# A change to a kernel

A Trainium2 kernel in raw Bass. Each change is traced through the code before it is run; then its result is given, and at the end why.

## The inputs

From the reference program:

~~~python
D_MODEL = 2048
BATCH = 1
SEQ = 256
DEPTH = 2
CHUNK = 64
N_LEFT_CHUNKS = 8
BAND = (N_LEFT_CHUNKS + 1) * CHUNK
A_HEADS = 16
A_HEAD_DIM = 64
A_WIDTH = A_HEADS * A_HEAD_DIM
MAX_REL = 128
N_REL = 2 * MAX_REL + 1
S5_WIDTH = D_MODEL // 2
S5_GROUP = 16
S5_GROUPS = S5_WIDTH // S5_GROUP
S5_STATE = 64
DT_MIN = 0.001
DT_MAX = 0.1
C_HEADS = 16
C_HEAD_DIM = 128
C_WIDTH = C_HEADS * C_HEAD_DIM
Q_BLOCK = 128
EVEN_MIX = A_WIDTH + S5_WIDTH
W_IN_EVEN = 3 * A_WIDTH + S5_WIDTH + A_WIDTH + S5_WIDTH
W_IN_ODD = 3 * C_WIDTH + C_WIDTH + C_HEADS
N_EVEN = (DEPTH + 1) // 2
N_ODD = DEPTH // 2
EPS = 1e-6
N_EVEN_2 = (DEPTH + 1) // 2
N_ODD_2 = DEPTH // 2
NORM_EPS = 1e-6
NEG_INF = -1e30
FORCE_SCORE = 1e30
TINY = 1e-30
D_A = D_MODEL
A_DK = 128
A_HEADS_2 = D_A // 128
A_DV = D_A // A_HEADS_2
A_QK = A_HEADS_2 * A_DK
A_CHUNK = 64
D_B = D_MODEL
B_HEADS = 16
B_DH = D_B // B_HEADS
B_KV = 4
B_HPG = B_HEADS // B_KV
B_KVW = B_KV * B_DH
CMP_LEN = 32
CMP_STRIDE = 16
SEL_LEN = 64
def setup_inputs(seed=0):
    out = dict(first_inputs(seed))
    for name, value in second_inputs(seed + 1).items():
        if name != "x":
            out[name + "_2"] = value
    return out
def setup_inputs(seed=0):
    import zlib
    import numpy as np
    out = dict(_drawn_inputs(seed))
    spreads = {}
    factors = {'norm_even_g': 3.808,
     's5_lambda_re': 64.0,
     's5_lambda_im': 33.88,
     's5_log_dt': 34.128,
     's5_b_re': 47.48,
     's5_b_im': 48.336,
     's5_c_re': 47.368,
     's5_c_im': 48.808,
     'w_glu': 3.265,
     'b_glu': 33.26,
     'norm_odd_g': 8.0}
    for name, (base, spread) in spreads.items():
        noise = np.random.default_rng([zlib.crc32(name.encode()), seed]).standard_normal(out[name].shape)
        drawn = base * np.exp(spread * noise) if base else spread * noise
        out[name] = __import__('jax').numpy.asarray(drawn.astype(out[name].dtype))
    for name, factor in factors.items():
        out[name] = (out[name] * factor).astype(out[name].dtype)
    return out
~~~

## The kernel

This version passes the check below. Parts that the changes do not touch are left out, as marked.

~~~python
from contextlib import ExitStack
import math
import numpy as np
import concourse.bass as bass
from concourse import mybir
F32 = mybir.dt.float32
U32 = mybir.dt.uint32
ALU = mybir.AluOpType
ACT = mybir.ActivationFunctionType
AX_X = mybir.AxisListType.X
P = 128
T = 256
D = 2048
KT = D // P
HALF = P
RING = 7
SLOTS = 12
TILES = 16
SLOT = TILES * P
# ... lines 20 to 26 stand in the diff
HPG = 4
NCMP = 15
N_BLOCKS = GROUPS * NCMP
EARLY_TILES = 7
FIRST_LATE = 18
# ... lines 32 to 72 left out
class Steps:
# ... lines 74 to 82 left out
    def enter(self, i, per):
        self.base, self.n, self.i, self.per = self.base + self.n, 0, i, per
# ... lines 85 to 87 left out
class Load:
    def __init__(self, slot, src, width, freed, others=0):
        self.slot, self.src, self.width, self.freed, self.others = slot, src, width, freed, others
class Phase:
    def __init__(self, turns, units, loads, scratch=()):
        self.turns, self.units, self.loads, self.scratch = turns, units, loads, scratch
class Fast:
    def __init__(self, ph, pairs, kh, first, one_set=False, offset=0, between=0):
        self.ph, self.pairs, self.kh, self.first, self.one_set = ph, pairs, kh, first, one_set
        self.offset, self.between = offset, between
    def unit(self, q, n):
        return self.offset + (7 + self.between) * q + n
    def number(self, i, q):
        return self.first + len(self.pairs) * i + q
    def bank(self, q):
        return 0 if self.one_set else 3 * q
# ... lines 104 to 131 left out
def program(nc, a, out):
    with ExitStack() as ctx:
        def sb(name, shape, dt=F32):
            return ctx.enter_context(nc.sbuf_tensor(name, shape, dt))
# ... lines 136 to 140 left out
        psum = ctx.enter_context(nc.psum_tensor("psum", [P, 8, 512], F32))
        bank = [psum[:, n, :] for n in range(8)]
        ring = sb("ring", [P, RING, SLOT])
# ... lines 144 to 155 left out
        ssq = sb("ssq", [P, T])
        rstd = sb("rstd", [P, T])
        sq = sb("sq", [P, 2, T])
        unused = sb("unused", [P, 1])
# ... lines 160 to 166 stand in the diff
        vN = sb("vN", [P, T])
        vN2 = sb("vN2", [P, T])
        prob = sb("prob", [P, 2, 384])
        probT = sb("probT", [P, 2, 384])
# ... lines 171 to 175 left out
        gate = sb("gate", [P, T])
        gz = sb("gz", [P, T])
# ... lines 178 to 188 left out
        w6 = sb("w6", [P, 2, 2, T])
        small = score[:, 1, 0:T]
        picked = score[:, 0, :].rearrange("p (l b t) -> p l b t", l=NEAR, b=2)
        summed = score[:, 1, T:T + 2 * TB].rearrange("p (b t) -> p b t", b=2)
# ... lines 193 to 202 stand in the diff
        pairs4 = ((0, 1, None), (2, 3, None))
        out1 = Phase(4, 14, four("w_out1", (0, 1, 2, 3)), (5, 6))
        forget = Phase(1, 1, [Load(7, tiles("w_forget", 0), KT * HEADS, 1)])
        odd1 = Phase(TWO_HEADS, 28, [Load(n % 4, tiles("w_odd1", n), SLOT, 7 * (n // 2) + 6 + n % 2) for n in range(8)],
                     (5, 6))
        out2 = Phase(4, 14, four("w_out2", (0, 1, 2, 3)), (5, 6))
        hgrn = Phase(HEADS, 14, [Load((0, 1, 2, 4)[n], tiles("w_hgrn", n), SLOT, (6, 7, 13, 14)[n]) for n in range(4)],
                     (3,))
        gates = Phase(1, 0, [Load(10, tiles("w_gates", 0), KT * 3 * HEADS + P - 3 * HEADS, 0)])
        cmp_in = Phase(1, 28, [Load((5, 6, 0, 1, 2, 4, 6, 5)[n], tiles("w_cmp_in", n), SLOT, 7 * (n // 2) + 6 + n % 2)
                               for n in range(8)])
        cmp_w1 = Phase(1, 4, [Load((3, 4, 2, 6)[n], tiles("w_cmp1", (0, 2, 1, 3)[n]), SLOT, 2 * (n // 2) + 2)
                              for n in range(4)] + [Load(9, tiles("w_cmp2", 0), 2 * P, 4)])
        nsa = Phase(GROUPS, 42, [Load(n % 4, tiles("w_nsa", n), SLOT, 7 * (n // 2) + 6 + n % 2) for n in range(12)],
                    (5, 6))
        out3 = Phase(8, 14, four("w_out3", (0, 1, 2, 3)), (5, 6, 8, 9))
        rg = Phase(RGB, 14, [Load(n, tiles("w_rg", n), SLOT, (6, 7, 13, 14)[n]) for n in range(4)] +
                   [Load(7, tiles("w_rgg", 0), 8 * P, 11)])
        first, rest = four("w_out4", (0, 1, 2, 3)), [Load(8 + n, tiles("w_out4b", n), 8 * P, 7 * n + 7)
                                                     for n in range(2)]
        out4 = Phase(4, 14, [first[0], first[1], rest[0], first[2], first[3], rest[1]])
        phases = plan([even1, glu, out1, forget, odd1, out2, hgrn, gates, cmp_in, cmp_w1, nsa, out3,
                       rg, out4])
        cmp_w1.loads[0].free0 = cmp_in.base + 1
        fast1, fast2 = Fast(out1, pairs4, 8, 0), Fast(out2, pairs4, 8, 40)
        fast_h = Fast(hgrn, pairs4, 8, 48, True)
        fast_nsa = Fast(nsa, tuple((2 * n, 2 * n + 1, None) for n in range(6)), 8, 48 + 2 * HEADS + GROUPS, True)
        fast_c = Fast(cmp_in, tuple((2 * n, 2 * n + 1, None) for n in range(4)), 8, 48 + 2 * HEADS, True)
        fast_odd = Fast(odd1, tuple((2 * n, 2 * n + 1, None) for n in range(4)), 8, 8, True)
# ... lines 232 to 239 stand in the diff
        ring_flat = ring[:, :, :].rearrange("p s n -> p (s n)")
        def at(slot, c0, c1):
            if slot == 11:
                return mix_flat[:, 8 * T + c0:8 * T + c1]
# ... lines 244 to 258 left out
        for f in (fast1, fast_odd, fast2, fast_nsa, fast3):
            f.spare, f.spare_slots = [lower(5), at(5, HALF_SLOT, SLOT), lower(6)], (5, 5, 6)
        fast_h.spare, fast_h.spare_slots = [wides[2][:, 0:HALF_SLOT], wides[2][:, HALF_SLOT:SLOT], lower(3)], (3, 3, 3)
        fast_c.spare, fast_c.spare_slots = [wides[2][:, 0:HALF_SLOT], wides[2][:, HALF_SLOT:SLOT],
                                            wides[0][:, 0:HALF_SLOT]], (3, 3, 3)
        compressed_in = wide_b[:, :, :].rearrange("p (b g) t -> p g b t", g=GROUPS)
        fast_e.spare, fast_e.spare_slots = [lower(5), at(5, HALF_SLOT, SLOT), wides[1][:, HALF_SLOT:SLOT]], (5, 5)
# ... lines 266 to 275 left out
        def pieces(f, q):
            n0, n1, more = f.pairs[q]
            lo, hi = (f.ph.loads[n].slot for n in (n0, n1))
            out = [([lower(lo), at(lo, HALF_SLOT, SLOT), lower(hi), at(hi, HALF_SLOT, SLOT)],
# ... lines 280 to 289 left out
        sums_even = [sums_in(x[:, :, :].rearrange("p k t -> p (k t)"), 8)[:, f] for f in range(4)]
# ... lines 291 to 299 left out
        sums4 = [sums_in(ring_flat[:, 4 * SLOT:4 * SLOT + 40 * P], 10)[:, f] for f in range(4)]
# ... lines 301 to 304 left out
        near_low, near_high, head_gate = qT[:, 0:P], kT, (gate, vN)
# ... lines 306 to 313 left out
        used = ctx.enter_context(nc.semaphore("used"))
# ... lines 315 to 319 left out
        def done(ph, i, unit):
            return ph.base + i * ph.units + unit
# ... lines 322 to 342 left out
        for f in (fast_e, fast1, fast_odd, fast2, fast_h, fast_c, fast_nsa, fast3, fast_rg, fast4):
            f.sums_made = even_sums if f is fast_e else sums_made
        first_read, later_read = signal("first_read"), signal("later_read")
        q_ready, k_ready, v_ready = signal("q_ready"), signal("k_ready"), signal("v_ready")
# ... lines 347 to 354 left out
        za_tanh, za_used, zb_tanh, zb_used = (signal(n) for n in ("za_tanh", "za_used", "zb_tanh", "zb_used"))
# ... lines 356 to 418 left out
        def after(n):
            return n + CREDIT
# ... lines 421 to 437 left out
        def _(sp):
            def fill(ph, ld, i, first):
                if ld.src is None:
                    sp.wait_ge(c_in_ready, after(i))
                    sp.wait_ge(bu_ready, after(4 * i))
                    sp.wait_ge(m_ready, after(2 * i))
                    sp.dma_start(ring[:, ld.slot, 0:512], a["s5_bc"][ds(i, 1)].rearrange("a p n -> (a p) n"))\
                        .then_inc(landed[ld.slot], 16)
                    for e in range(2):
                        rows = a["rel"][ds(2 * i + e, 1)].rearrange("a p n -> (a p) n")
                        sp.dma_start(ring[:, ld.slot, 512 + e * T:768 + e * T], rows)\
                            .then_inc(landed[ld.slot], 16)
                    return
                if first:
                    if ld.free0:
                        sp.wait_ge(used, ld.free0)
                    elif ld.slot == 11:
                        sp.wait_ge(sum_ready, after(1))
                else:
                    back, unit = ld.free_later
                    sp.wait_ge(used, ph.base + (i + back) * ph.units + unit)
                sp.dma_start(at(ld.slot, 0, ld.width), ld.src(i)).then_inc(landed[ld.slot], 16)
            sp.dma_start(par[:, :], a["params"]).then_inc(par_in, 16)
            square_mats = CONSTS["ones"][0] + P
            sp.dma_start(con[:, 0:square_mats], a["consts"][:, 0:square_mats]).then_inc(ones_in, 16)
            for c in range(4):
                sp.dma_start(x[:, 4 * c:4 * c + 4, :], a["xT"][4 * c:4 * c + 4].rearrange("k p t -> p k t"))\
                    .then_inc(x_in[c], 16)
            fill(even1, even1.loads[0], 0, True)
            sp.dma_start(con[:, square_mats:], a["consts"][:, square_mats:]).then_inc(con_in, 16)
            for ph in phases:
                for ld in sorted(ph.loads[1 if ph is even1 else 2 if ph is nsa else 0:],
# ... lines 470 to 472 left out
                        for early in nsa.loads[0:2]:
                            fill(nsa, early, 0, True)
                if ph.turns > 1:
                    with sp.Fori(1, ph.turns) as i:
# ... lines 477 to 483 stand in the diff
                sp.dma_start(out[k:k + n].rearrange("k p t -> p k t"), x[:, k:k + n, :]).then_inc(stored, 16)
            sp.wait_ge(stored, 16 * len(STORES))
        @block.tensor
        def _(pe):
            def product(ph, i, n, dst, k0=0, k1=KT, h_from=None):
                if k0 == 0:
                    wait_load(pe, ph, i, n)
                for k in range(k0, k1):
                    if h_from is not None:
                        pe.wait_ge(h_ready, after(h_from + k + 1))
                    mm = pe.matmul(dst[:, 0:T], tile(ph, n, k), h[:, k, :], start=k == 0, stop=k == KT - 1)
                if k1 == KT:
                    mm.then_inc(used, 1)
# ... lines 497 to 503 left out
            def norm(out_n):
# ... lines 505 to 507 left out
                pe.matmul(bank[7][:, 0:T], ones, sq[:, 1, :], start=False, stop=True).then_inc(sum_ready, 1)
# ... lines 509 to 531 left out
            def block_products(f, i, q, act, sums, sums_needed, late=None, banks_free=(), hooks=(), begun=0,
                               tokens_out=False, last_form=None):
                ph, kh = f.ph, f.kh
                g = f.number(i, q)
# ... lines 536 to 555 left out
                pe.wait_ge(first_read, after(2 * g))
# ... lines 557 to 583 left out
                pe.wait_ge(first_read, after(2 * g + 1))
# ... lines 585 to 595 left out
            def out_proj(f, turns, first, lo, hi, sums, sums_needed, late=None, banks_free=()):
                act = of_mix(lo, hi)
                start = 0 if late is None else 1
                if late is not None:
                    for q in range(2):
                        block_products(f, first, q, act, sums, sums_needed, None if q else late,
                                       () if q else banks_free, (), late[0] if q else 0)
                with pe.Fori(start, turns) as i:
                    for q in range(2):
                        block_products(f, first + i, q, act, sums, sums_needed, None, () if q else banks_free)
# ... lines 606 to 616 left out
            def of_h(half, j, cols):
                return h[:, 8 * half + j, cols]
            misc = ring[:, 6, :]
            def drives(i):
                pe.wait_ge(bu_used, after(4 * i))
                pe.wait_ge(u_ready, after(i + 1))
                wait_load(pe, even1, i, 4)
# ... lines 624 to 641 left out
            def all_reads(f, i, q):
                g = f.number(i, q)
                pe.wait_ge(first_read, after(2 * g + 2))
                pe.wait_ge(later_read, after(5 * g + 5))
            def scores(i):
                all_reads(fast_e, i, 0)
# ... lines 648 to 655 left out
            def turn_head(i, e):
                pe.wait_ge(p_ready, after(2 * i + e + 1))
                turn_probs(bank[HEAD_BANKS[e]], prob[:, e, :]).then_inc(pt_ready, 1)
            def mix_values(i):
                pe.wait_ge(v_ready, after(i + 1))
# ... lines 661 to 666 left out
                    mm = pe.matmul(dst[:, P:T], vN[:, P + 64 * e:P + 64 * e + 64], probT[:, e, T:T + P],
                                   start=False, stop=True)
                mm.then_inc(o_ready, 1)
            def values_and_gates(i):
# ... lines 671 to 685 stand in the diff
                for k in range(k0, k1):
                    mm = pe.matmul(bank[GLU_BANKS[b % 4]][:, 0:T], tile(glu, b // 2, 8 * (b % 2) + k), mix[:, 16 + k, :],
                                   start=k == 0, stop=k == 7)
                if k1 == 8:
                    mm.then_inc(used, 1)
            wait_load(pe, even1, 0, 0)
            unscaled(lambda k: tile(even1, 0, k), bank[0][:, 0:T], raw, 0)
            from_x(even1, 1, bank[1], 6)
            from_x(even1, 2, bank[2], 1)
            drives(0)
            pe.wait_ge(h_ready, after(KT))
            values_and_gates(0)
            with pe.Fori(1, PAIRS) as i:
# ... lines 699 to 709 stand in the diff
            wait_load(pe, glu, 0, 1)
            glu_block(2, 0, 7)
            pe.wait_ge(y_mixed, after(PAIRS))
            for b in range(8):
# ... lines 714 to 724 left out
            def two_heads(i, first):
                s_base = 2 * PAIRS
                def scores():
                    k_pair = fast_odd.number(i, 1)
                    pe.wait_ge(first_read, after(2 * k_pair + 2))
# ... lines 730 to 735 left out
                def mix_values():
                    v_pair = fast_odd.number(i, 2)
                    pe.wait_ge(o_used, after(PAIRS + i))
                    pe.wait_ge(first_read, after(2 * v_pair + 2))
# ... lines 740 to 754 left out
                else:
                    block_products(fast_odd, i, 0, of_h, sums_odd, 12)
                block_products(fast_odd, i, 1, of_h, sums_odd, 12)
                block_products(fast_odd, i, 2, of_h, sums_odd, 12, None, (), ((3, scores),), 0, True)
                block_products(fast_odd, i, 3, of_h, sums_odd, 12, None, (),
# ... lines 760 to 794 left out
            def attend(j):
                v_pair = fast_h.number(j, 1)
                pe.wait_ge(att_ready, after(j + 1))
                pe.wait_ge(first_read, after(2 * v_pair + 2))
# ... lines 799 to 817 left out
            def head(i, first, second=False):
                f_pair = fast_h.number(i, 0)
                if first:
# ... lines 821 to 828 left out
                    pe.wait_ge(first_read, after(2 * f_pair + 2))
# ... lines 830 to 832 left out
                else:
                    j = i - 1
                    block_products(fast_h, i, 0, of_h, sums_h, 48, None, (),
                                   ((3, lambda: pe.wait_ge(block_made, after(i))), (7 if second else 5, lambda: levels(j))),
                                   0, False, (first_pair_form, after(i)))
                    block_products(fast_h, i, 1, of_h, sums_h, 48, None, (),
# ... lines 839 to 860 left out
            pe.wait_ge(first_read, after(2 * fast_nsa.first))
# ... lines 862 to 896 left out
            def all_read(i, q):
                g = fast_nsa.number(i, q)
                pe.wait_ge(first_read, after(2 * g + 2))
# ... lines 900 to 982 left out
        def _(s):
# ... lines 984 to 991 left out
            def norm_pair():
# ... lines 993 to 997 left out
                s.activation(sq[:, 0, :], ssq[:, :], ACT.Abs_reciprocal_sqrt).then_inc(final_guess, 1)
            def keep_raw(block, g, dst):
                s.activation(dst, block, ACT.Copy, scale=g).then_inc(raw_ready, 1)
            def first_reads(f, i, q, dst, added=None, between=None):
                n_pair = f.number(i, q)
                s.wait_ge(used, done(f.ph, i, f.unit(q, 1)))
                s.wait_ge(later_read, after(5 * n_pair - 1))
                s.activation(kept, bank[f.bank(q)][:, 0:P], ACT.Copy).then_inc(first_read, 1)
                if between is not None:
                    between()
                s.wait_ge(used, done(f.ph, i, f.unit(q, 5)))
                if added is not None:
                    s.wait_ge(x_added, after(added))
                s.activation(dst[:, 0, 0:P], bank[f.bank(q)][:, 0:P], ACT.Copy).then_inc(first_read, 1)
            def block_reads(f, turns, first, x_before, tail=None, g=None, x_raw=None, scaled=None,
# ... lines 1013 to 1022 left out
                def turn(n, final, between=None):
                    i = first + n
                    for q in range(2):
                        added = x_before + 2 * i + q
                        first_reads(f, i, q, block_pair, added, None if q else between)
                        if tail is None:
                            continue
                        if final and q:
                            for c in range(2):
# ... lines 1032 to 1039 left out
                                square = s.activation(sq[:, c, :], one(x, k), ACT.Square)
# ... lines 1041 to 1047 left out
                        two = s.activation(sq[:, :, :], x[:, ds(4 * n + 2 * q, 2), :], ACT.Square)
# ... lines 1049 to 1099 left out
            def gelu(i):
                s.wait_ge(y_used, after(i + 1))
                s.activation(gate[:, :], gz[:, :], ACT.Square, scale=math.sqrt(GELU_C)).then_inc(y_squared, 1)
                s.wait_ge(gelu_in, after(i + 1))
                s.activation(sq[:, 1, :], gate[:, :], ACT.Tanh, scale=GELU_S).then_inc(gelu_t, 1)
            def even_turn(i, first, last):
                st.enter(i if first else i - 1, 0 if last else 6)
                s.wait_ge(used, done(even1, i, 1))
# ... lines 1108 to 1110 left out
                if not first:
                    first_reads(fast_e, i, 0, q_and_k, None, lambda: gelu(i - 1))
                if not last:
                    angles(i + 1)
                s.wait_ge(used, done(even1, i, 9))
                s.activation(vN[:, :], bank[0][:, 0:T], ACT.Copy).then_inc(v_ready, 1)
                def softmax():
                    for e in range(2):
                        s.wait_ge(m_ready, after(2 * i + e + 1))
                        exps(score[:, e, :], prob[:, e, :], [nmax[:, e, t:t + 1] for t in range(2)],
                             [psums[:, e, t:t + 1] for t in range(2)], 64 ** -0.5).then_inc(e_ready, 1)
                    for e in range(2):
                        s.wait_ge(r_ready, after(2 * i + e + 1))
# ... lines 1124 to 1141 stand in the diff
            s.wait_ge(con_in, 16)
            s.wait_ge(s5_made, after(1))
            angles(0)
            rotations(0)
# ... lines 1146 to 1150 left out
            for b in range(8):
                s.wait_ge(used, done(glu, 0, b + 1))
                s.wait_ge(glu_mixed, after(b - 1))
                s.activation(sq[:, b % 2, :], bank[GLU_BANKS[b % 4]][:, 0:T], ACT.Tanh, bias=bgh[:, b:b + 1], scale=0.25)\
# ... lines 1155 to 1161 left out
            def two_heads(i, first):
                if not first:
                    first_reads(fast_odd, i, 0, q_two)
                first_reads(fast_odd, i, 1, k_two)
                first_reads(fast_odd, i, 2, v_two)
# ... lines 1167 to 1170 left out
                z_pair = fast_odd.number(i, 3)
                s.wait_ge(used, done(odd1, i, 22))
                s.wait_ge(later_read, after(5 * z_pair - 1))
                s.activation(kept, bank[0][:, 0:P], ACT.Copy).then_inc(first_read, 1)
# ... lines 1175 to 1177 left out
                s.wait_ge(used, done(odd1, i, 26))
                s.activation(z_two[:, 0, 0:P], bank[0][:, 0:P], ACT.Copy).then_inc(first_read, 1)
                s.wait_ge(first_read, after(2 * z_pair + 2))
                s.wait_ge(later_read, after(5 * z_pair + 5))
                s.activation(gate_two, z_two, ACT.Tanh, scale=0.5).then_inc(z_tanh, 1)
# ... lines 1183 to 1188 left out
            def gate_of(j):
                g_pair = fast_h.number(j, 1)
                s.wait_ge(first_read, after(2 * g_pair + 2))
                s.wait_ge(later_read, after(5 * g_pair + 5))
                s.wait_ge(hq_used, after(j + 1))
                s.activation(gate[:, :], value_gate[:, 1, :], ACT.Tanh, scale=0.5).then_inc(hg_tanh, 1)
# ... lines 1195 to 1229 left out
            def query_gate(i):
                s.wait_ge(later_read, after(5 * fast_h.number(i, 0) + 5))
                s.wait_ge(hg_used, after(i))
                s.activation(gate[:, :], fq[:, 1, :], ACT.Tanh, scale=0.5).then_inc(hq_tanh, 1)
# ... lines 1234 to 1245 left out
            def first_head():
                st.enter(0, 1)
# ... lines 1248 to 1250 left out
                s.wait_ge(used, done(hgrn, 0, 8))
                s.activation(value_gate[:, 0, :], bank[0][:, 0:T], ACT.Copy).then_inc(first_read, 2)
                decays_low(0)
                s.wait_ge(used, done(hgrn, 0, 14))
# ... lines 1255 to 1258 left out
            def head(i, second):
                st.enter(0 if second else i - 2, 4)
                first_reads(fast_h, i, 0, fq)
# ... lines 1262 to 1275 left out
                first_reads(fast_h, i, 1, value_gate, None, between)
# ... lines 1277 to 1298 left out
            for n in range(2):
                rows = slice(64 * n, 64 * n + N_BLOCKS)
                s.wait_ge(used, done(cmp_w1, 0, 3 + n))
# ... lines 1302 to 1322 left out
            def gates_of(i, q, heads):
                g = fast_nsa.number(i, q)
                s.wait_ge(first_read, after(2 * g + 2))
                s.wait_ge(later_read, after(5 * g + 5))
                for e in heads:
                    s.wait_ge(z_used, after(g_base + 4 * i + e - 1))
                    s.activation(head_gate[e % 2][:, :], zs[e // 2][:, e % 2, :], ACT.Tanh, scale=0.5).then_inc(z_tanh, 1)
# ... lines 1330 to 1358 left out
            def rg_block(i, first):
                def of(c, name):
                    return cur[:, 8 * c + RG_COLS[name]:8 * c + RG_COLS[name] + 1]
                x_pair, z_pair = fast_rg.number(i, 0), fast_rg.number(i, 1)
                st.enter(0 if first else i - 1, 1)
                if not first:
                    first_reads(fast_rg, i, 0, xpad[:, :, 4:T + 4], None, lambda: root(i - 1))
                    s.wait_ge(used, done(rg, i, 8))
                    s.wait_ge(later_read, after(5 * z_pair - 1))
                    s.activation(kept, bank[3][:, 0:P], ACT.Copy).then_inc(first_read, 1)
# ... lines 1369 to 1377 left out
                if not first:
                    s.wait_ge(used, done(rg, i, 12))
                    s.activation(z_rg[:, 0, 0:P], bank[3][:, 0:P], ACT.Copy).then_inc(first_read, 1)
# ... lines 1381 to 1387 left out
                s.wait_ge(first_read, after(2 * z_pair + 2))
                s.wait_ge(later_read, after(5 * z_pair + 5))
                s.activation(z_gate, z_rg, ACT.Tanh, scale=0.5).then_inc(rgg_tanh, 1)
# ... lines 1391 to 1398 left out
        def _(g):
# ... lines 1400 to 1408 left out
            def turn_inputs(i):
                g.wait_ge(landed[6], even1.loads[4].land0 + i * even1.loads[4].land_per)
# ... lines 1411 to 1495 left out
            g.wait_ge(first_read, after(2 * third + 2))
            g.wait_ge(later_read, after(5 * third + 5))
            g.wait_ge(used, done(cmp_in, 0, 24))
            g.wait_ge(forms_made, after(2 * fast_c.number(0, GROUPS - 1) + 2))
# ... lines 1500 to 1527 left out
        def _(v):
# ... lines 1529 to 1550 left out
            def scale(x_raw, first=None):
                for k, n in ((0, 1), (1, 1), (2, 2), (4, 2), (6, 2), (8, 4), (12, 4)):
                    v.tensor_tensor(h[:, k:k + n, :], x_raw[:, k:k + n, :],
                                    rstd[:, :].unsqueeze(1).to_broadcast([P, n, T]), ALU.mult).then_inc(h_ready, n)
                    if k == 6 and first is not None:
                        v.wait_ge(used, done(first, 0, 1))
# ... lines 1557 to 1572 left out
            def three_forms(f, i, q, first=False):
                for n in f.pairs[q]:
                    if n is not None:
                        v.wait_ge(landed[f.ph.loads[n].slot], f.ph.loads[n].land0 + i * f.ph.loads[n].land_per)
                if not first:
                    v.wait_ge(used, done(f.ph, i, f.unit(q, -4)))
                else:
                    for s in f.spare_slots[0:2]:
                        v.wait_ge(used, f.ph.scratch_free[s])
                for (b11, b21, b12, b22), (t2, t1, t4) in pieces(f, q):
                    st.mark(v.tensor_tensor(t1, b12, b11, ALU.subtract))
                    st.mark(v.tensor_tensor(b12, b12, b22, ALU.subtract))
                st.settle()
                for n, ((b11, b21, b12, b22), (t2, t1, t4)) in enumerate(pieces(f, q)):
                    ins = v.tensor_tensor(t2, b22, t1, ALU.subtract)
                    if n == len(pieces(f, q)) - 1:
                        ins.then_inc(forms_made, 1)
                    else:
                        st.mark(ins)
            def fourth_form(f, i, q, first=False):
                g = f.number(i, q)
                v.wait_ge(forms_made, after(2 * g + 1))
                if len(pieces(f, q)) > 1:
                    st.settle()
                if not first:
                    v.wait_ge(used, done(f.ph, i, f.unit(q, -1)))
                else:
                    for s in f.spare_slots[2:]:
                        v.wait_ge(used, f.ph.scratch_free[s])
                for n, ((b11, b21, b12, b22), (t2, t1, t4)) in enumerate(pieces(f, q)):
                    ins = v.tensor_tensor(t4, b21, t2, ALU.subtract)
                    if n == len(pieces(f, q)) - 1:
                        ins.then_inc(forms_made, 1)
                    else:
                        st.mark(ins)
            def first_sum(f, i, q):
                g = f.number(i, q)
                v.wait_ge(used, done(f.ph, i, f.unit(q, 2)))
                v.wait_ge(first_read, after(2 * g + 1))
                v.wait_ge(later_read, after(5 * g))
                v.tensor_tensor(part_b, bank[f.bank(q) + 1][:, 0:P], kept, ALU.add).then_inc(later_read, 1)
            def two_sums(f, i, q, dst):
                g = f.number(i, q)
                second, third = (bank[f.bank(q) + n][:, 0:P] for n in (1, 2))
                v.wait_ge(used, done(f.ph, i, f.unit(q, 4)))
                v.tensor_tensor(part_c, second, kept, ALU.add).then_inc(later_read, 1)
                v.wait_ge(later_read, after(5 * g + 2))
                v.tensor_tensor(dst[:, 1, P:T], third, part_c, ALU.add).then_inc(later_read, 1)
# ... lines 1621 to 1623 left out
            def fourth_sum(f, i, q, dst):
                v.wait_ge(used, done(f.ph, i, f.unit(q, 6)))
                v.tensor_tensor(dst[:, 0, P:T], bank[f.bank(q) + 1][:, 0:P], kept, ALU.add).then_inc(later_read, 1)
            def fifth_sum(f, i, q, dst):
                v.wait_ge(used, done(f.ph, i, f.unit(q, 7)))
                v.tensor_tensor(dst[:, 1, 0:P], bank[f.bank(q) + 2][:, 0:P], part_b, ALU.add).then_inc(later_read, 1)
            def combine(f, i, q, more, block, tail, between=None, scaled=False, final=False, early=None):
# ... lines 1631 to 1651 left out
                if final:
                    v.wait_ge(first_read, after(2 * g + 2))
# ... lines 1654 to 1670 left out
                v.wait_ge(first_read, after(2 * g + 2))
# ... lines 1672 to 1774 left out
            scale(raw, even1)
# ... lines 1776 to 1811 left out
            def y_sum(i):
                v.wait_ge(y_ready, after(4 * i + 4))
                v.wait_ge(skip_made, after(i + 1))
                v.tensor_tensor(gz[:, :], bank[5][:, T:2 * T], skip[:, :], ALU.add).then_inc(y_used, 1)
            def y_cubed(i):
                v.wait_ge(y_squared, after(i + 1))
                v.wait_ge(y_used, after(i + 1))
                v.scalar_tensor_tensor(gate[:, :], gate[:, :], 1.0, gz[:, :], ALU.add, ALU.mult).then_inc(gelu_in, 1)
            def y_out(i, n):
                v.wait_ge(gelu_t, after(i + 1))
                v.scalar_tensor_tensor(mix[:, n, :].rearrange("p a t -> p (a t)"), sq[:, 1, :], 1.0, gz[:, :], ALU.add,
# ... lines 1823 to 1835 left out
            def even_turn(i, first, last):
                then(v.tensor_copy(cur[:, 0:4], s5[:, 0, ds(4 * i, 4)]))
                if not first:
                    y_sum(i - 1)
                    fourth_form(fast_e, i, 0)
                    y_cubed(i - 1)
                    first_sum(fast_e, i, 0)
                    y_out(i - 1, ds(i + 15, 1))
                drive(i, 0)
                scan(0)
                if not first:
                    two_sums(fast_e, i, 0, q_and_k)
                rotate(i, 0)
                states(i, 1)
# ... lines 1850 to 1878 stand in the diff
                                       gz[:, :], ALU.mult, ALU.mult).then_inc(o_used, 1)
            v.wait_ge(s5_made, after(1))
            phases_of(0)
            for n, (unit, sem, times) in enumerate(((7, first_read, 2), (8, later_read, 5))):
                v.wait_ge(used, done(even1, 0, unit))
                v.tensor_tensor(q_and_k[:, n, :], bank[1 + n][:, 0:T], rstd[:, :], ALU.mult).then_inc(sem, times)
# ... lines 1885 to 1894 stand in the diff
            y_sum(PAIRS - 1)
            y_cubed(PAIRS - 1)
            y_out(PAIRS - 1, slice(PAIRS + 15, PAIRS + 16))
            v.wait_ge(y_mixed, after(PAIRS))
            v.wait_ge(zb_used, after(PAIRS))
            for b in range(8):
                v.wait_ge(glu_t, after(b + 1))
                then(v.scalar_tensor_tensor(w4[:, b % 2, :], sq[:, b % 2, :], 1.0, mix[:, 16 + b, :], ALU.add, ALU.mult))
                v.scalar_tensor_tensor(mix[:, 8 + b, :], w4[:, b % 2, :], 0.125, mix[:, 24 + b, :], ALU.mult, ALU.mult)\
                    .then_inc(glu_mixed, 1)
                if b == 3:
                    three_forms(fast1, 0, 0, True)
                    fourth_form(fast1, 0, 0, True)
# ... lines 1908 to 1917 left out
            v.wait_ge(used, done(forget, 0, 1))
# ... lines 1919 to 1922 left out
            three_forms(fast_odd, 0, 1)
            for e in range(2):
                v.wait_ge(used, done(odd1, 0, 6 + e))
                copied = v.tensor_tensor(q_two[:, e, :], bank[3 + e][:, 0:T], rstd[:, :], ALU.mult)
                copied.then_inc(later_read if e else first_read, 5 if e else 2)
            fourth_form(fast_odd, 0, 1)
# ... lines 1929 to 1934 left out
            def two_heads(i, first, last):
                base = 2 * PAIRS + 2 * i
                if not first:
                    three_sums(fast_odd, i, 0, q_two)
                    three_forms(fast_odd, i, 1)
                    fourth_sum(fast_odd, i, 0, q_two)
                    fifth_sum(fast_odd, i, 0, q_two)
                    fourth_form(fast_odd, i, 1)
                three_sums(fast_odd, i, 1, k_two)
                three_forms(fast_odd, i, 2)
                fourth_sum(fast_odd, i, 1, k_two)
                fifth_sum(fast_odd, i, 1, k_two)
                fourth_form(fast_odd, i, 2)
# ... lines 1948 to 1956 left out
                three_forms(fast_odd, i, 3)
                fourth_sum(fast_odd, i, 2, v_two)
# ... lines 1959 to 1962 left out
                fifth_sum(fast_odd, i, 2, v_two)
                fourth_form(fast_odd, i, 3)
                three_sums(fast_odd, i, 3, z_two)
                if last:
                    three_forms(fast2, 0, 0)
                else:
                    three_forms(fast_odd, i + 1, 0)
                fourth_sum(fast_odd, i, 3, z_two)
                fifth_sum(fast_odd, i, 3, z_two)
                if last:
                    fourth_form(fast2, 0, 0)
                else:
                    fourth_form(fast_odd, i + 1, 0)
# ... lines 1976 to 1986 left out
            with v.Fori(1, TWO_HEADS - 1) as i:
                st.enter(i - 1, 14)
# ... lines 1989 to 1994 left out
            def from_raw(ph, unit, dst, src, sem, times):
                v.wait_ge(used, done(ph, 0, unit))
                v.tensor_tensor(dst, src[:, 0:T], rstd[:, :], ALU.mult).then_inc(sem, times)
            def forget_in(i, raw=False):
                f_pair = fast_h.number(i, 0)
                v.wait_ge(first_read, after(2 * f_pair + 2))
# ... lines 2001 to 2012 left out
            def queries_of(i):
                v.wait_ge(hq_tanh, after(i + 1))
                v.scalar_tensor_tensor(qs, gate[:, :], 1.0, fq[:, 1, :], ALU.add, ALU.mult).then_inc(hq_used, 1)
# ... lines 2016 to 2077 left out
            def two_forms(i, q, first=False):
# ... lines 2079 to 2082 left out
                else:
                    v.wait_ge(used, done(hgrn, i, 7 * q - 4))
# ... lines 2085 to 2091 left out
            def last_form(i):
                v.wait_ge(used, done(hgrn, i, 6))
                (b11, b21, b12, b22), (t2, t1, t4) = pieces(fast_h, 1)[0]
                v.tensor_tensor(t4, b21, t2, ALU.subtract).then_inc(last_form_made, 1)
            def value_block(i):
                (b11, b21, b12, b22), _ = pieces(fast_h, 1)[0]
                v.wait_ge(forms_made, after(2 * fast_h.number(i, 1) + 2))
                v.tensor_tensor(b12, b12, b22, ALU.subtract).then_inc(value_block_made, 1)
            def first_pair_last(i):
                v.wait_ge(forms_made, after(2 * fast_h.number(i, 0) + 2))
                v.wait_ge(used, done(hgrn, i, -1))
# ... lines 2103 to 2163 left out
            v.wait_ge(used, done(hgrn, HEADS - 1, 10))
# ... lines 2165 to 2199 left out
            v.wait_ge(first_read, after(2 * last_pair + 2))
# ... lines 2201 to 2214 left out
            v.wait_ge(used, done(cmp_w1, 0, 2))
# ... lines 2216 to 2324 left out
            def convolve(i):
                x_pair = fast_rg.number(i, 0)
                v.wait_ge(first_read, after(2 * x_pair + 2))
# ... lines 2328 to 2449 left out
def lay_out(i):
    def col(v, width):
        return np.reshape(v, (width, P)).T
    def cut(w, first, width=P):
# ... lines 2454 to 2503 left out
    out = dict(
        xT=np.ascontiguousarray(i["x"][0].T).reshape(KT, P, T), params=par, consts=shape_constants(),
        rel=np.ascontiguousarray(rel), s5_bc=bc.reshape(PAIRS, P, 4 * P),
        w_even1=series(we, [[3072 + P * n, P * n, 1024 + P * n, 2048 + P * n, 4096 + P * n, 5120 + P * n]
# ... lines 2508 to 2542 left out
~~~

## The check

Each version is built for the chip and then run in the instruction-level simulator with its race detector on. The run must end, and the outputs must be finite and agree with the reference within bounds. A version can fail by a data race, a semaphore race, a deadlock, NaN or inf, wrong values, a read of memory that it has not written, or a refusal by the build. The simulator fills memory that was never written with NaN and refuses most reads of bytes that still belong to an earlier tile. The race detector takes semaphore waits and drains, with what follows from them, as order. Queue order serves between TensorE's matmuls and transposes, except in the row-tile case below; on another engine it does not order a compute instruction's write after an earlier compute instruction's read, whatever the distance. It also counts as data races, when nothing orders them, two engines on one PSUM bank and 32-partition quadrant, reads included; two matmuls from different row tiles of one tiling mode into one bank and quadrant; and two Pool instructions in which different Q7 cores both read or both write the same 16 partitions, the cores being counted from each operand's start partition. A wait on an engine's compute instruction covers its earlier compute instructions. Most reads of SBUF or PSUM bytes last written under another tensor's name are refused, padding included.

## Change 1, to the kernel above

~~~diff
--- before.py
+++ after.py
@@ -20,7 +20,6 @@
 HALF_SLOT = SLOT // 2
 CREDIT = 12
 PAIRS = 8
-EVEN = 2 * PAIRS
 HEADS = 16
 TWO_HEADS = HEADS // 2
 GROUPS = 4
@@ -160,7 +159,6 @@
         uT = sb("uT", [P, T])
         q_and_k = sb("q_and_k", [P, 2, T])
         qT, kT = q_and_k[:, 0, :], q_and_k[:, 1, :]
-        z_in = sb("z_in", [P, 2, T])
         third_state = sb("third_state", [P, 2, T])
         skip = sb("skip", [P, T])
         kT2 = sb("kT2", [P, T])
@@ -193,10 +191,10 @@
         cur = sb("cur", [P, 32])
         def tiles(name, n):
             return lambda i: a[name][ds(i, 1), n].rearrange("a p n -> (a p) n")
-        even1 = Phase(PAIRS, 16, [Load(0, tiles("w_even1", 0), SLOT, 1), Load(1, tiles("w_even1", 1), SLOT, 7),
+        even1 = Phase(PAIRS, 11, [Load(0, tiles("w_even1", 0), SLOT, 1), Load(1, tiles("w_even1", 1), SLOT, 7),
                                   Load(2, tiles("w_even1", 2), SLOT, 8), Load(11, tiles("w_even1", 3), SLOT, 9),
-                                  Load(6, None, 0, 16, 2), Load(3, tiles("w_even1", 4), SLOT, 15),
-                                  Load(4, tiles("w_even1", 5), SLOT, 16)], (5,))
+                                  Load(6, None, 0, 11, 2), Load(3, tiles("w_even1", 4), SLOT, 10),
+                                  Load(4, tiles("w_even1", 5), SLOT, 11)], (5,))
         glu = Phase(1, 8, [Load(n, tiles("w_glu", n), SLOT, 2 * n + 2) for n in range(4)])
         def four(name, slots):
             return [Load(slots[n], tiles(name, n), SLOT, (6, 7, 13, 14)[n]) for n in range(4)]
@@ -232,8 +230,8 @@
         fast3, fast_rg = Fast(out3, pairs4, 8, 72 + 2 * HEADS + GROUPS), Fast(rg, pairs4, 8, 88 + 2 * HEADS + GROUPS)
         fast4 = Fast(out4, ((0, 1, 2), (3, 4, 5)), 10, 88 + 2 * HEADS + 2 * RGB + GROUPS)
         for f in (fast1, fast2, fast_h, fast_c, fast_nsa, fast_odd, fast3, fast_rg, fast4):
-            f.first += EVEN
-        fast_e = Fast(even1, ((1, 2, None), (5, 6, None)), 8, 0, True, 1, 1)
+            f.first += PAIRS
+        fast_e = Fast(even1, ((1, 2, None),), 8, 0, True, 1)
         mix_flat = mix[:, :, :].rearrange("p k t -> p (k t)")
         wides = [w[:, :, :].rearrange("p k t -> p (k t)") for w in (wide_a, wide_b, wide_c)]
         h_flat = h[:, :, :].rearrange("p k t -> p (k t)")
@@ -477,7 +475,7 @@
                         for ld in ph.loads:
                             fill(ph, ld, i, False)
                 if ph is glu:
-                    sp.wait_ge(used, done(even1, PAIRS - 1, 16))
+                    sp.wait_ge(used, done(even1, PAIRS - 1, 11))
                     sp.dma_start(x[:, :, :], a["xT"].rearrange("k p t -> p k t")).then_inc(x_back, 16)
             for k, n in STORES:
                 sp.wait_ge(x_final, after(k + n))
@@ -671,15 +669,16 @@
                 pe.wait_ge(first_read, after(2 * fast_e.number(i, 1)))
                 values(even1, i, 3, bank[0])
                 scores(i)
-                pe.wait_ge(v_ready, after(i + 1))
-                block_products(fast_e, i, 1, of_h, sums_even, 4, None, (),
-                               ((5, lambda: (turn_head(i, 0), turn_head(i, 1))),))
+                product(even1, i, 5, bank[1])
+                for e in range(2):
+                    turn_head(i, e)
+                product(even1, i, 6, bank[2])
             def even_turn(i):
                 pe.wait_ge(first_read, after(2 * fast_e.number(i, 0)))
                 product(even1, i, 0, bank[0])
                 mix_values(i - 1)
                 pe.wait_ge(u_ready, after(i + 1))
-                block_products(fast_e, i, 0, of_h, sums_even, 4, None, (),
+                block_products(fast_e, i, 0, of_h, sums_even, 4, None, ((za_used, after(i)), (zb_used, after(i))),
                                ((1, lambda: read_outs(i - 1)), (2, lambda: drives(i))))
                 values_and_gates(i)
             def glu_block(b, k0, k1):
@@ -699,11 +698,12 @@
                 even_turn(i)
             last = PAIRS - 1
             pe.wait_ge(y_mixed, after(last))
-            pe.wait_ge(first_read, after(2 * EVEN))
+            pe.wait_ge(first_read, after(2 * PAIRS))
             wait_load(pe, glu, 0, 0)
             glu_block(0, 0, 7)
             mix_values(last)
-            pe.wait_ge(later_read, after(5 * EVEN))
+            pe.wait_ge(za_used, after(PAIRS))
+            pe.wait_ge(zb_used, after(PAIRS))
             glu_block(1, 0, 7)
             read_outs(last)
             pe.wait_ge(bu_used, after(4 * PAIRS))
@@ -1124,18 +1124,17 @@
                         for tt, cols in ((0, slice(0, P)), (1, slice(P, 384))):
                             ins = s.activation(prob[:, e, cols], prob[:, e, cols], ACT.Copy, scale=pinv[:, e, tt:tt + 1])
                         ins.then_inc(p_ready, 1)
-                first_reads(fast_e, i, 1, z_in, None, softmax)
+                softmax()
                 for e in range(2):
                     s.wait_ge(pt_ready, after(2 * i + e + 1))
                     s.activation(probT[:, e, :], bank[HEAD_BANKS[e]][:, 0:384], ACT.Copy).then_inc(pt_used, 1)
-                z_pair = fast_e.number(i, 1)
-                s.wait_ge(first_read, after(2 * z_pair + 2))
-                s.wait_ge(later_read, after(5 * z_pair + 5))
+                s.wait_ge(used, done(even1, i, 10))
                 s.wait_ge(y_mixed, after(i))
                 s.wait_ge(za_used, after(i))
                 s.wait_ge(zb_used, after(i))
-                s.activation(gate[:, :], z_in[:, 0, :], ACT.Tanh, scale=0.5).then_inc(za_tanh, 1)
-                s.activation(sq[:, 0, :], z_in[:, 1, :], ACT.Tanh, scale=0.5).then_inc(zb_tanh, 1)
+                s.activation(gate[:, :], bank[1][:, 0:T], ACT.Tanh, scale=0.5).then_inc(za_tanh, 1)
+                s.wait_ge(used, done(even1, i, 11))
+                s.activation(sq[:, 0, :], bank[2][:, 0:T], ACT.Tanh, scale=0.5).then_inc(zb_tanh, 1)
                 if not last:
                     rotations(i + 1)
                 st.leave(PAIRS - 2 if not first and not last else 1)
@@ -1850,29 +1849,23 @@
                 if not first:
                     fourth_sum(fast_e, i, 0, q_and_k)
                     fifth_sum(fast_e, i, 0, q_and_k)
-                    three_forms(fast_e, i, 1)
-                fourth_form(fast_e, i, 1)
                 drive(i, 2)
                 maxima(i)
-                first_sum(fast_e, i, 1)
                 scan(2)
                 for e in range(2):
                     v.wait_ge(e_ready, after(2 * i + e + 1))
                     v.wait_ge(p_ready, after(2 * i))
                     v.reciprocal(pinv[:, e, :], psums[:, e, :]).then_inc(r_ready, 1)
-                two_sums(fast_e, i, 1, z_in)
                 rotate(i, 2)
                 states(i, 3)
-                fourth_sum(fast_e, i, 1, z_in)
-                fifth_sum(fast_e, i, 1, z_in)
                 if not last:
                     phases_of(i + 1)
                     three_forms(fast_e, i + 1, 0)
                 v.wait_ge(za_tanh, after(i + 1))
-                v.scalar_tensor_tensor(gz[:, :], gate[:, :], 1.0, z_in[:, 0, :], ALU.add, ALU.mult).then_inc(za_used, 1)
+                v.scalar_tensor_tensor(gz[:, :], gate[:, :], 1.0, bank[1][:, 0:T], ALU.add, ALU.mult).then_inc(za_used, 1)
                 v.wait_ge(zb_tanh, after(i + 1))
                 v.scalar_tensor_tensor(mix[:, ds(24 + i, 1), :].rearrange("p a t -> p (a t)"), sq[:, 0, :], 1.0,
-                                       z_in[:, 1, :], ALU.add, ALU.mult).then_inc(zb_used, 1)
+                                       bank[2][:, 0:T], ALU.add, ALU.mult).then_inc(zb_used, 1)
                 v.wait_ge(za_used, after(i + 1))
                 v.wait_ge(o_ready, after(i + 1))
                 v.scalar_tensor_tensor(mix[:, ds(i, 1), :].rearrange("p a t -> p (a t)"), bank[5][:, 0:T], 0.5,
@@ -1885,10 +1878,9 @@
             v.wait_ge(h_ready, after(KT))
             sums(sums_even, h[:, 0:8, :], h[:, 8:16, :], 0, made=even_sums)
             v.sem_inc(forms_made, 2)
-            three_forms(fast_e, 0, 1)
             even_turn(0, True, False)
             with v.Fori(1, PAIRS - 1) as i:
-                st.enter(i - 1, 33)
+                st.enter(i - 1, 31)
                 even_turn(i, False, False)
                 st.leave(PAIRS - 2)
             even_turn(PAIRS - 1, False, True)
~~~

### Trace

1. The diff in order.
   - Constants and buffers: `EVEN` and `z_in` go.
   - `even1`: 16 units become 11. Slot 6 is freed at 11, slot 3 at 10, slot 4 at 11.
   - Fast objects: the later `first` values shift by 8. `fast_e` has one pair, offset 1.
   - SP: the `x_back` load waits for unit 11.
   - PE `values_and_gates`: the second pair becomes `product` 5 to bank 1, two `turn_head`, then `product` 6 to bank 2. The `v_ready` wait goes.
   - PE `even_turn`: `banks_free` gets `za_used` and `zb_used`.
   - PE tail: 2*PAIRS first reads, then za/zb waits in place of `later_read`.
   - ScalarE: softmax stands alone, and the tanhs read banks 1 and 2.
   - VectorE: the forms and sums of pair 1 go, the gates read banks 1 and 2, and the marks per turn become 31.

2. Units. Turn 0: u is 1, `from_x(..., 6)` reaches 7, the next reaches 8 (VectorE waits for 7 and 8), values 9, products 10 and 11. Turn 1: product 0, seven block products (2 to 8), values 9, then 10 and 11. Both give 11. Load indices 5 and 6 are slots 3 and 4, last read at units 10 and 11, which match the freed values. Slots 1 and 2 keep 7 and 8.

3. Tile layout. Would tiles once read as blocks suit a plain `product`? `pieces` takes the lower and upper half of each slot as b11, b21 and b12, b22, which is the k-order of one output block. Tiles 1 and 2 of the same series are read plainly in turn 0 and as blocks later. The same series gives 4 and 5 the 4096 and 5120 columns, so the layout serves both forms.

4. Counts. `number(i, 0)` is i. `first_read` gets 2 in turn 0 and 2 per turn after, 16 in all, as `after(2 * PAIRS)` asks. The retained `after(2 * fast_e.number(i, 1))` is now 2(i+1): 2 in turn 0 and 8 in turn 3, exactly both reads of this turn's pair, before values overwrite bank 0. `later_read` ends at 40 and `fast1.first` = 8 asks 5*8 = 40.

5. Forms. `sem_inc(forms_made, 2)` stands for g=0. Near the end of turn 0 `three_forms(fast_e, 1, 0)` makes 3, and `fourth_form` waits for 2*1+1 = 3 and makes 4. After turn 7 the count is 16 = 2*8, where `fast1` begins.

6. Scratch. `three_forms(fast_e, i+1, 0)` waits for `unit(0, -4)` = -3, that is 11(i+1)-3, unit 8 of turn i. All seven products are then done, the ones that read slot 5 among them, and PE needed the fourth form first, so VectorE's own older reads are covered too. `fourth_form` waits for unit 0, all of the previous turn, before wide_b is rewritten.

7. Banks 1 and 2, writing. `scores(i)` begins with `all_reads(fast_e, i, 0)`: 2i+2 and 5i+5. In turn 0 these are the two `tensor_tensor` reads of banks 1 and 2. Products 5 and 6 come after `scores`, so every earlier reader has finished.

8. Banks 1 and 2, reading. ScalarE waits for unit 10 before bank 1 and unit 11 before bank 2. PE may write bank 2 during the bank 1 tanh; those are different banks. VectorE reads bank 1 after `za_tanh` and bank 2 after `zb_tanh`. In turn i PE's next pair waits for both used semaphores at `after(i)`, which are turn i-1's reads. The place of that wait in `block_products` is left out.

9. Bank 0 lost a wait: `pe.wait_ge(v_ready, after(i + 1))` stood before its next writer. Now turn i+1's product 0 writes bank 0, and the `v_ready` wait of `mix_values(i)` comes after it. Is the vN copy still ordered? `turn_head(i, 0)` waits for `p_ready` after 2i+1. ScalarE increments that after the vN copy, and a wait on an engine's compute instruction covers its earlier compute instructions. The same wait protects the first glu block.

10. Lost ScalarE waits. `later_read` 5z+5 used to put `rotations(i + 1)` behind `states(i, 3)`. Its body is left out. `phases_of(i + 1)` follows `states(i, 3)` on VectorE, and the start order angles, phases, rotations suggests that rotations consume the phases; no printed line proves the wait. The gate overwrite keeps `y_mixed` and `za_used`, and sq keeps `zb_used`.

11. Lost VectorE waits. `two_sums` of pair 1 waited on its own part_c before `rotate(i, 2)`, covering everything up to that add. The Trainium skill warns that the VectorE drain does not make a same-engine read-after-write safe, so this matters. `e_ready` still covers all up to `maxima`, and only scan(2) and the reciprocals lie after it. `rotate(0, 0)` follows `scan(0)` in turn 0 with no sums between, so `rotate` appears to carry its own order. gz is written after `za_tanh`, which ScalarE issues after `y_mixed` i, so `y_out(i-1)` has read it.

12. kept and part_b. Turn i+1's kept write waits for 5(i+1)-1, past `fourth_sum(i)`. `first_sum` waits for 5g, past the fifth sum's read of part_b.

13. Marks. A one-piece `three_forms` marks twice; `fourth_form` and the sums mark nothing. 33-2 = 31. Turn 0 never ran the removed inner call, and ScalarE's removed calls hold no mark, so its 6 stands.

14. Operands. Each new `scalar_tensor_tensor` has one PSUM tensor input, gate or sq being in SBUF. The Trainium skill allows at most one PSUM tensor input on VectorE. ScalarE reads PSUM freely and the destinations are SBUF. Nothing printed still uses `z_in` or `EVEN`.

15. Could it deadlock? PE turn i needs za/zb of turn i-1. These need units 10 and 11 of turn i-1, already issued, and landed slots 1 and 2 of turn i, which SP fills after units 7 and 8. `mix_values(i-1)` precedes the new wait, and VectorE's `o_ready` wait comes after `zb_used`. SP's slot 3 and 4 loads wait for units 10 and 11 of the previous turn. No cycle appears.

16. Tail. Glu block 0 follows 16 first reads. Blocks 1 and 2 follow `za_used` and `zb_used` at 8, which VectorE reaches without glu. x is reloaded after unit 11, when no pair reads its sums any longer.

17. Weighing: every printed count agrees. The riskiest new access is VectorE's read of bank 1 or 2 against the next turn's block products, closed by `((za_used, after(i)), (zb_used, after(i)))`. What remains open is the unseen bodies of `rotations` and `block_products`. The forecast is a pass.

Verdict before the run: it passes the check (chance of passing: 84 in 100).

### Result

The version passed the check. It also gave the right result on a Trainium2 chip.

## Why change 1 passed

A near version failed with a data race:

~~~text
PsumBankConflict: PSUM bank conflict (core 0): PE WRITE(psum) and the earlier DVE READ(psum) both use PSUM bank 1, partitions 0-31, and nothing orders them: the earlier instruction is DVE instruction #563 and engine PE is only synchronized with DVE instructions through #552.
[cut]
~~~

From that version to this one:

~~~diff
--- before.py
+++ after.py
@@ -703,5 +703,6 @@
             glu_block(0, 0, 7)
             mix_values(last)
-            pe.wait_ge(later_read, after(5 * PAIRS))
+            pe.wait_ge(za_used, after(PAIRS))
+            pe.wait_ge(zb_used, after(PAIRS))
             glu_block(1, 0, 7)
             read_outs(last)
~~~

Products 5 and 6 now leave the gate inputs in PSUM banks 1 and 2, and VectorE reads them there last: `bank[1][:, 0:T]` before `za_used`, `bank[2][:, 0:T]` before `zb_used`. PE must not write those banks earlier. The easiest place to miss is after the loop, before `glu_block(1, 0, 7)`.

The near version waited there on `later_read` at `after(5 * PAIRS)`. That semaphore gets 5 per turn, 40 in all, and the last increment is `fifth_sum` of turn 7. The two gate reads follow it on VectorE, so the wait leaves them open. Its message fits: PE writes bank 1 while DVE read #563 is only covered through #552. Likely the pair is the `za_used` read and the glu block; `GLU_BANKS` is left out.

This version waits for `za_used` and `zb_used` at `after(PAIRS)`, which are raised by the reads themselves. Inside the loop the same pair at `after(i)` is given to `block_products`, and `scores(i)` waits through `all_reads` before product 5. The rule, from the check's text, is that two engines on one bank and quadrant need an order. The Trainium skill's page on PSUM reports a collision error and wrong data on silicon. The near version on a chip: not run.

The trace in hindsight. The forecast was right. Steps 8 and 16 decided it: PE's next writes to banks 1 and 2 wait for `za_used` and `zb_used`, in the loop at i and after it at 8. Step 17 put the greatest risk inside the loop, while the near version broke in the tail, which step 16 covered. Steps 8 and 10 rested on left-out bodies, `block_products` and `rotations`; step 11 inferred that `rotate` carries its own order, and step 9 assumed the bank of the first glu block. The pass shows no race the detector found at those places and that the 31 marks were accepted; it does not show which hidden line orders them.

To carry over. When a result that was copied to SBUF is now read straight from PSUM, recheck every later writer of that bank, the one after the loop included, and make it wait on a semaphore raised by the new last read, since a count tied to the former reads can be reached too early.
